# A change to a kernel

A Trainium2 kernel in Tile. Each change is traced through the code before it is run; then its result is given, and at the end why.

## The reference

~~~python
import math
import jax, jax.numpy as jnp
from jax import lax
import numpy as np
D_MODEL = 1024
BATCH = 1
SEQ = 1024
DEPTH = 2
CHUNK = 64
PAST_CHUNKS = 8
BAND = (PAST_CHUNKS + 1) * CHUNK
PAD = PAST_CHUNKS * CHUNK
N_LAYERS_A = DEPTH // 2
N_LAYERS_B = DEPTH - N_LAYERS_A
HEAD_DIM = 64
A_HEADS = D_MODEL // HEAD_DIM
A_WIDTH = A_HEADS * HEAD_DIM
MAX_REL = 128
B_HEADS = D_MODEL // (2 * HEAD_DIM)
B_WIDTH = B_HEADS * 2 * HEAD_DIM
ROT_DIM = HEAD_DIM // 4
ROPE_THETA = 500000.0
Q_BLOCK = 128
RMS_EPS = 1e-6
NEG_INF = -1e30
kernel_name = "yoco_chunked_relpos_diff_attention_trunk"
def rmsnorm(t, g):
    tf = t.astype(jnp.float32)
    y = tf * lax.rsqrt(jnp.mean(tf * tf, axis=-1, keepdims=True) + RMS_EPS)
    return (y * g.astype(jnp.float32)).astype(t.dtype)
def partial_rope(t, positions):
    half = ROT_DIM // 2
    inv_freq = jnp.power(jnp.float32(ROPE_THETA), -jnp.arange(half, dtype=jnp.float32) * 2.0 / ROT_DIM)
    ang = positions.astype(jnp.float32)[..., None] * inv_freq
    ang = ang.reshape(ang.shape[:2] + (1,) * (t.ndim - 3) + (half,))
    cos = jnp.cos(ang).astype(t.dtype)
    sin = jnp.sin(ang).astype(t.dtype)
    t1 = t[..., :half]
    t2 = t[..., half:ROT_DIM]
    return jnp.concatenate([t1 * cos - t2 * sin, t2 * cos + t1 * sin, t[..., ROT_DIM:]], axis=-1)
def chunk_band_attention(q, k, v, positions, rel_bias):
    B, S, H, dh = q.shape
    n_chunks = S // CHUNK
    scale = 1.0 / math.sqrt(dh)
    qt = q.transpose(0, 2, 1, 3).reshape(B, H, n_chunks, CHUNK, dh).transpose(2, 0, 1, 3, 4)
    kp = jnp.pad(k.transpose(0, 2, 1, 3), ((0, 0), (0, 0), (PAD, 0), (0, 0)))
    vp = jnp.pad(v.transpose(0, 2, 1, 3), ((0, 0), (0, 0), (PAD, 0), (0, 0)))
    posp = jnp.pad(positions, ((0, 0), (PAD, 0)))
    def one_chunk(args):
        qc, c = args
        start = c * CHUNK
        kb = lax.dynamic_slice_in_dim(kp, start, BAND, axis=2)
        vb = lax.dynamic_slice_in_dim(vp, start, BAND, axis=2)
        kpos = lax.dynamic_slice_in_dim(posp, start, BAND, axis=1)
        qpos = lax.dynamic_slice_in_dim(positions, start, CHUNK, axis=1)
        valid = (start + jnp.arange(BAND)) >= PAD
        rel = jnp.clip(qpos[:, :, None] - kpos[:, None, :], -MAX_REL, MAX_REL) + MAX_REL
        bias = jnp.take(rel_bias, rel, axis=1).transpose(1, 0, 2, 3)
        s = jnp.einsum('bhqd,bhkd->bhqk', qc, kb).astype(jnp.float32) * scale
        s = s + bias.astype(jnp.float32)
        s = jnp.where(valid[None, None, None, :], s, NEG_INF)
        p = jax.nn.softmax(s, axis=-1)
        return jnp.einsum('bhqk,bhkd->bhqd', p.astype(vb.dtype), vb)
    out = lax.map(one_chunk, (qt, jnp.arange(n_chunks)))
    return out.transpose(1, 0, 3, 2, 4).reshape(B, S, H * dh)
def diff_attention(q, k, v, lam):
    B, S, H, _, dh = q.shape
    n_blocks = S // Q_BLOCK
    scale = 1.0 / math.sqrt(dh)
    qb = q.transpose(0, 2, 3, 1, 4).reshape(B, H, 2, n_blocks, Q_BLOCK, dh).transpose(3, 0, 1, 2, 4, 5)
    kchunk = jnp.arange(S) // CHUNK
    def one_block(args):
        qblk, bi = args
        s = jnp.einsum('bhmqd,bhmkd->bhmqk', qblk, k).astype(jnp.float32) * scale
        qchunk = (bi * Q_BLOCK + jnp.arange(Q_BLOCK)) // CHUNK
        mask = kchunk[None, :] <= qchunk[:, None]
        s = jnp.where(mask[None, None, None], s, NEG_INF)
        p = jax.nn.softmax(s, axis=-1)
        a = p[:, :, 0] - lam * p[:, :, 1]
        return jnp.einsum('bhqk,bhkd->bhqd', a.astype(v.dtype), v)
    out = lax.map(one_block, (qb, jnp.arange(n_blocks)))
    return out.transpose(1, 0, 3, 2, 4).reshape(B, S, H, 2 * dh)
def setup_inputs(seed: int = 0) -> dict:
    key = jax.random.key(seed)
    ks = jax.random.split(key, 20)
    f32 = jnp.float32
    nrm = lambda k, shp, s: jax.random.normal(k, shp, f32) * s
    x = jax.random.normal(ks[0], (BATCH, SEQ, D_MODEL), f32)
    offset = jax.random.randint(ks[1], (BATCH, 1), 0, 64, dtype=jnp.int32) * CHUNK
    positions = (offset + jnp.arange(SEQ, dtype=jnp.int32)[None, :]).astype(jnp.int32)
    return {
        "x": x,
        "positions": positions,
        "a_norm_pre": 1.0 + nrm(ks[2], (N_LAYERS_A, D_MODEL), 0.01),
        "a_w_in": nrm(ks[3], (N_LAYERS_A, D_MODEL, 4 * A_WIDTH), D_MODEL ** -0.5),
        "a_rel_bias": nrm(ks[4], (N_LAYERS_A, A_HEADS, 2 * MAX_REL + 1), 0.5),
        "a_w_out": nrm(ks[5], (N_LAYERS_A, A_WIDTH, D_MODEL), A_WIDTH ** -0.5),
        "a_norm_post": 1.0 + nrm(ks[6], (N_LAYERS_A, D_MODEL), 0.01),
        "kv_norm": 1.0 + nrm(ks[7], (D_MODEL,), 0.01),
        "kv_w": nrm(ks[8], (D_MODEL, 2 * B_WIDTH), D_MODEL ** -0.5),
        "b_norm_pre": 1.0 + nrm(ks[9], (N_LAYERS_B, D_MODEL), 0.01),
        "b_w_in": nrm(ks[10], (N_LAYERS_B, D_MODEL, 2 * B_WIDTH), D_MODEL ** -0.5),
        "b_lambda_q1": nrm(ks[11], (N_LAYERS_B, HEAD_DIM), 0.1),
        "b_lambda_k1": nrm(ks[12], (N_LAYERS_B, HEAD_DIM), 0.1),
        "b_lambda_q2": nrm(ks[13], (N_LAYERS_B, HEAD_DIM), 0.1),
        "b_lambda_k2": nrm(ks[14], (N_LAYERS_B, HEAD_DIM), 0.1),
        "b_subln": 1.0 + nrm(ks[15], (N_LAYERS_B, 2 * HEAD_DIM), 0.01),
        "b_w_out": nrm(ks[16], (N_LAYERS_B, B_WIDTH, D_MODEL), B_WIDTH ** -0.5),
        "b_norm_post": 1.0 + nrm(ks[17], (N_LAYERS_B, D_MODEL), 0.01),
    }
def reference(x, positions, a_norm_pre, a_w_in, a_rel_bias, a_w_out, a_norm_post,
              kv_norm, kv_w, b_norm_pre, b_w_in, b_lambda_q1, b_lambda_k1,
              b_lambda_q2, b_lambda_k2, b_subln, b_w_out, b_norm_post):
    B, S, _ = x.shape
    h = x
    k_sh = None
    v_sh = None
    for layer in range(DEPTH):
        if layer < N_LAYERS_A:
            i = layer
            u = rmsnorm(h, a_norm_pre[i])
            proj = u @ a_w_in[i]
            q, k, v, g = jnp.split(proj, 4, axis=-1)
            q = q.reshape(B, S, A_HEADS, HEAD_DIM)
            k = k.reshape(B, S, A_HEADS, HEAD_DIM)
            v = v.reshape(B, S, A_HEADS, HEAD_DIM)
            o = chunk_band_attention(q, k, v, positions, a_rel_bias[i])
            y = (o * jax.nn.silu(g)) @ a_w_out[i]
            h = h + rmsnorm(y, a_norm_post[i])
            if layer == N_LAYERS_A - 1:
                kv = rmsnorm(h, kv_norm) @ kv_w
                ks_, vs_ = jnp.split(kv, 2, axis=-1)
                ks_ = partial_rope(ks_.reshape(B, S, B_HEADS, 2, HEAD_DIM), positions)
                k_sh = ks_.transpose(0, 2, 3, 1, 4)
                v_sh = vs_.reshape(B, S, B_HEADS, 2 * HEAD_DIM).transpose(0, 2, 1, 3)
        else:
            j = layer - N_LAYERS_A
            lam_init = 0.8 - 0.6 * math.exp(-0.3 * layer)
            lam = (jnp.exp(jnp.sum(b_lambda_q1[j].astype(jnp.float32) * b_lambda_k1[j].astype(jnp.float32)))
                   - jnp.exp(jnp.sum(b_lambda_q2[j].astype(jnp.float32) * b_lambda_k2[j].astype(jnp.float32)))
                   + lam_init)
            u = rmsnorm(h, b_norm_pre[j])
            proj = u @ b_w_in[j]
            q, g = jnp.split(proj, 2, axis=-1)
            q = partial_rope(q.reshape(B, S, B_HEADS, 2, HEAD_DIM), positions)
            o = diff_attention(q, k_sh, v_sh, lam)
            o = rmsnorm(o, b_subln[j]) * (1.0 - lam_init)
            y = (o.reshape(B, S, B_WIDTH) * jax.nn.silu(g)) @ b_w_out[j]
            h = h + rmsnorm(y, b_norm_post[j])
    return h
_drawn_inputs = setup_inputs
def setup_inputs(seed=0):
    import zlib
    import numpy as np
    out = dict(_drawn_inputs(seed))
    spreads = {}
    factors = {'a_norm_pre': 3.009,
     'a_norm_post': 5.557,
     'kv_norm': 7.52,
     'b_norm_pre': 7.511,
     'b_subln': 8.0,
     'b_norm_post': 8.0}
    for name, (base, spread) in spreads.items():
        noise = np.random.default_rng([zlib.crc32(name.encode()), seed]).standard_normal(out[name].shape)
        drawn = base * np.exp(spread * noise) if base else spread * noise
        out[name] = __import__('jax').numpy.asarray(drawn.astype(out[name].dtype))
    for name, factor in factors.items():
        out[name] = (out[name] * factor).astype(out[name].dtype)
    return out
~~~

## The kernel

This version passes the check below. Parts that the changes do not touch are left out, as marked.

~~~python
import heapq
import math
from collections import defaultdict
from contextlib import ExitStack
import concourse.bass as bass
import concourse.tile as tile
from concourse import mybir
from concourse.masks import make_identity
from concourse._compat import with_exitstack
F32 = mybir.dt.float32
F32R = mybir.dt.float32r
BF16 = mybir.dt.bfloat16
I32 = mybir.dt.int32
AF = mybir.ActivationFunctionType
ALU = mybir.AluOpType
AX = mybir.AxisListType
PSUM = bass.MemoryType.PSUM
DRAM = bass.MemoryType.DRAM
S = 1024
D = 1024
P = 128
NT = S // P
NC = D // P
AH = 16
NREL = 257
EPS = 1e-6
NEG = -1.0e30
BIG = 3.0e38
LAM_INIT = 0.8 - 0.6 * math.exp(-0.3 * 1)
INV2PI = 1.0 / (2.0 * math.pi)
RMAGIC = 12582912.0
def _split_two_pi(bits, n):
    out, rem = [], 2.0 * math.pi
    for k in range(n):
        e = math.floor(math.log2(abs(rem)))
        q = 2.0 ** (e - bits + 1)
        c = math.floor(rem / q) * q
        out.append(c)
        rem -= c
    out.append(rem)
    return out
TWO_PI_PARTS = _split_two_pi(11, 3)
def bcast_rows(ap, n):
    return ap.broadcast_to([P, n])
class Ticks:
    def __init__(self):
        self.pos = self.seq = 0
        self.pre = defaultdict(list)
        self.post = defaultdict(list)
        self.filler = None
    def at(self, t, fn):
        self.pre[max(t, self.pos)].append(fn)
    def after(self, t, fn, rank=1):
        self._put(max(t, self.pos), fn, rank)
    def later(self, k, fn, rank=1):
        self._put(self.pos + k, fn, rank)
    def _put(self, t, fn, rank):
        self.seq += 1
        heapq.heappush(self.post[t], (rank, self.seq, fn))
# ... lines 60 to 75 left out
    def run(self, n, per):
        for _ in range(n):
            self.tick(per)
    def drain(self, per):
        while self.tick(per):
            pass
@with_exitstack
def trunk(ctx, tc, x, positions, a_norm_pre, a_w_in, a_rel_rev, a_w_out, a_norm_post,
# ... lines 84 to 86 left out
    V, A, G, T = nc.vector, nc.scalar, nc.gpsimd, nc.tensor
    dma = nc.sync.dma_start
    adma = nc.scalar.dma_start
    K = Ticks()
    START = 5
    AV = 4
# ... lines 93 to 98 left out
    cp = ctx.enter_context(tc.tile_pool(name="const", bufs=1))
    mp = ctx.enter_context(tc.tile_pool(name="main", bufs=2))
    dp = ctx.enter_context(tc.tile_pool(name="scratch", bufs=1, space=DRAM))
    psS = ctx.enter_context(tc.tile_pool(name="psS", bufs=1, space=PSUM))
    psP = ctx.enter_context(tc.tile_pool(name="psP", bufs=2, space=PSUM))
    psT = ctx.enter_context(tc.tile_pool(name="psT", bufs=3, space=PSUM))
    psV = ctx.enter_context(tc.tile_pool(name="psV", bufs=1, space=PSUM))
    bias_t = [dp.tile([NT + 1, P, 640], F32, name=f"bias_t{h}") for h in range(AH)]
    rev = dp.tile([AH, 383], F32, name="rev")
    skew = [dp.tile([P * 383], F32, name=f"skew{h}") for h in range(AH)]
    otA = [dp.tile([D, 256], F32, name=f"otA{p}") for p in range(4)]
    otB = [dp.tile([D, 256], F32, name=f"otB{p}") for p in range(4)]
    hsc = [dp.tile([P, D], F32, name=f"hsc{t}") for t in range(NT)]
    trig = dp.tile([3, 8, S], F32, name="trig")
    wcut = [dp.tile([P, 2, D], F32, name=f"wcut{k}") for k in range(32)]
    R1 = cp.tile([P, 16, 1024], F32R, name="R1")
    R2 = cp.tile([P, 16, 1024], F32R, name="R2")
    ident = cp.tile([P, P], F32, name="ident")
    mhalf = cp.tile([P, 1], F32, name="mhalf")
    mone = cp.tile([P, 1], F32, name="mone")
    halfpi = cp.tile([P, 1], F32, name="halfpi")
    def st():
        return mp.tile([P, 1], F32, tag="st", name="st", bufs=20)
    def acc_tile():
        return psP.tile([P, 512], F32, tag="pp", name="acc")
    def tp_tile():
        return psT.tile([P, 512], F32, tag="tp", name="tp")
    def av_tile():
        return psV.tile([P, 512], F32, tag="av", name="av")
    def transpose(dst, src):
        T.transpose(dst, src, ident)
    def inverse(a):
        r = st()
        G.tensor_tensor(out=r, in0=a, in1=mone, op=ALU.pow)
        return r
    def rstd_of(sums, n):
        r = st()
        if len(sums) == 2:
            G.tensor_scalar(out=r, in0=sums[0], scalar1=sums[1], scalar2=1.0 / n, op0=ALU.add, op1=ALU.mult)
            G.tensor_scalar(out=r, in0=r, scalar1=1.0, scalar2=EPS, op0=ALU.mult, op1=ALU.add)
        else:
            G.tensor_scalar(out=r, in0=sums[0], scalar1=1.0 / n, scalar2=EPS, op0=ALU.mult, op1=ALU.add)
        G.tensor_tensor(out=r, in0=r, in1=mhalf, op=ALU.pow)
        return r
    def sumsq(src, dump):
        ss = st()
        A.activation(dump, src, AF.Square, accum_out=ss)
        return ss
    def hi_of(src, hi):
        A.copy(out=hi, in_=src)
    def lo_of(src, hi, lo):
        V.tensor_tensor(out=lo, in0=src, in1=hi.bitcast(F32), op=ALU.subtract)
    def w_tile(name):
        return mp.tile([P, NC, P], F32R, tag="w", name=name, bufs=6)
    def w_split(w):
        hi, lo = w_tile("whi"), w_tile("wlo")
        K.later(0, lambda: hi_of(w, hi), 2)
        K.later(1, lambda: lo_of(w, hi, lo), 2)
        return hi, lo
    class Weights:
        def __init__(self, specs):
            self.specs, self.raw, self.cut = specs, {}, {}
        def load(self, k, queue=adma):
            if k < len(self.specs) and k not in self.raw:
                view, n = self.specs[k]
                self.raw[k] = w_tile("wst").bitcast(F32)
                queue(out=self.raw[k], in_=view[n])
        def ready(self, k):
            return k in self.cut
        def split(self, k):
            self.load(k + 1)
            self.cut[k] = w_split(self.raw[k])
    class Prepared:
        def __init__(self, specs):
            self.specs, self.cut, self.begun = specs, {}, set()
        def prepare(self, k):
            view, n, gain = self.specs[k]
            w = mp.tile([P, D], F32, tag="h", name="w", bufs=4)
            w3 = w.rearrange("p (c n) -> p c n", n=P)
            adma(out=w3, in_=view[n])
            def cut():
                hi = mp.tile([P, D], F32, tag="h", name="wh", bufs=4)
                K.later(0, lambda: hi_of(w, hi.bitcast(F32R)))
                K.later(1, lambda: lo_of(w, hi.bitcast(F32R), w.bitcast(F32R)), 2)
                K.later(3, lambda: [dma(out=wcut[k][:, 0, :], in_=hi), dma(out=wcut[k][:, 1, :], in_=w)])
            def scaled(half):
                c = slice(half * 4, half * 4 + 4)
                G.tensor_tensor(out=w3[:, c, :], in0=w3[:, c, :],
                                in1=gain[:, c].unsqueeze(2).broadcast_to([P, 4, P]), op=ALU.mult)
            for half in range(2):
                K.later(6 + half, lambda half=half: scaled(half), 2)
            K.later(8, cut)
        def load(self, k, queue=adma):
            if k < len(self.specs) and k not in self.cut:
                self.cut[k] = w_tile("whi"), w_tile("wlo")
                for l in range(2):
                    queue(out=self.cut[k][l].bitcast(F32), in_=wcut[k][:, l, :].rearrange("p (c n) -> p c n", n=P))
        def ready(self, k):
            return k in self.begun
        def split(self, k):
            self.begun.add(k)
            self.load(k + 1)
    def mm_group(w, xT):
        hi, lo = w
        acc = acc_tile()
        for c in range(NC):
            T.matmul(acc, lhsT=hi[:, c, :], rhs=xT(0, c), start=(c == 0), stop=False)
            yield acc
            T.matmul(acc, lhsT=hi[:, c, :], rhs=xT(1, c), start=False, stop=False)
            yield acc
            T.matmul(acc, lhsT=lo[:, c, :], rhs=xT(0, c), start=False, stop=(c == NC - 1))
            yield acc
    ORDER = ((0, 0), (1, 0), (0, 1), (1, 1), (2, 0), (3, 0), (2, 1), (3, 1))
    def proj_stream(W, xT, done, slow, quarters=False):
        seq = [(u, kind, half) for u in range(8) for kind, half in ORDER]
        if quarters:
            yield from mm_quarters(W, xT(0), done)
        for n, (u, kind, half) in enumerate(seq):
            if quarters and n < 2:
                continue
            m = 0
            for acc in mm_group(W.cut[4 * u + kind], xT(half)):
                m += 1
                if m == 2 and n + 1 < len(seq):
# ... lines 223 to 225 left out
                if m == 24:
                    done(u, kind, half, acc)
                yield
                if n >= 61 and m % slow == 0:
                    yield
    def mm_quarters(W, xT, done):
        accs = [acc_tile(), acc_tile()]
        for part in range(2):
            cs = slice(part * 256, part * 256 + 256)
            for kind in range(2):
                hi, lo = W.cut[kind]
                m = 0
                for c in range(NC):
                    for w, l in ((hi, 0), (hi, 1), (lo, 0)):
                        T.matmul(accs[kind][:, cs], lhsT=w[:, c, :], rhs=xT(l, c)[:, cs],
                                 start=(m == 0), stop=(m == 23))
                        m += 1
# ... lines 243 to 246 left out
    pcol = cp.tile([P, 8], I32, name="pcol")
    p0 = cp.tile([P, 1], I32, name="p0")
    dma(out=pcol, in_=positions.rearrange("o (p j) -> p (o j)", j=8))
    adma(out=p0, in_=positions[:, 0:1].broadcast_to([P, 1]))
    rr = cp.tile([AH, 383], F32, name="rr")
    adma(out=rr[:, 127:383], in_=rel[:, 0:256])
    xts = {}
    def x_load(t):
        if t < 4:
            xts[t] = mp.tile([P, D], F32, tag="h", name="xt", bufs=4)
        elif t < 7:
            xts[t] = lp.tile([P, D], F32, tag="s", name="xt", bufs=4)
        else:
            xts[t] = lp.tile([P, D], F32, tag="bb", name="xt", bufs=3)
        dma(out=xts[t], in_=x2[t * P:(t + 1) * P, :])
    x_load(0)
    gbc = mp.tile([P, D], F32, tag="gbc", name="gbc", bufs=1)
    dma(out=gbc, in_=a_norm_pre.broadcast_to([P, D]))
    x_load(1)
    WA = Weights([(w_in_a, kc * NC + u) for u in range(8) for kc in (1, 0, 2, 3)])
# ... lines 267 to 276 left out
    def x_rstd(t):
        return rstd_of([sumsq(xts[t], R2[:, 10 + t % 2, :])], D)
    frame = cp.tile([P, 8], I32, name="frame")
    G.iota(frame, pattern=[[1, 8]], base=0, channel_multiplier=8)
    ph = cp.tile([P, 8], I32, name="ph")
    pl = cp.tile([P, 8], I32, name="pl")
    p0h = cp.tile([P, 2], I32, name="p0h")
    dh = cp.tile([P, 8], F32, name="dh")
    dl = cp.tile([P, 8], F32, name="dl")
    p0f = cp.tile([P, 2], F32, name="p0f")
    fr = cp.tile([P, 8], F32, name="fr")
    dev = cp.tile([P, 1], F32, name="dev")
    V.tensor_scalar(out=ph, in0=pcol, scalar1=16, scalar2=None, op0=ALU.arith_shift_right)
    V.tensor_scalar(out=pl, in0=pcol, scalar1=65535, scalar2=None, op0=ALU.bitwise_and)
    V.tensor_scalar(out=p0h[:, 0:1], in0=p0, scalar1=16, scalar2=None, op0=ALU.arith_shift_right)
    V.tensor_scalar(out=p0h[:, 1:2], in0=p0, scalar1=65535, scalar2=None, op0=ALU.bitwise_and)
    V.tensor_copy(out=p0f, in_=p0h)
    V.tensor_copy(out=fr, in_=frame)
    V.tensor_copy(out=dh, in_=ph)
    V.tensor_copy(out=dl, in_=pl)
    V.tensor_scalar(out=dh, in0=dh, scalar1=p0f[:, 0:1], scalar2=65536.0, op0=ALU.subtract, op1=ALU.mult)
    V.scalar_tensor_tensor(out=dl, in0=dl, scalar=p0f[:, 1:2], in1=fr, op0=ALU.subtract, op1=ALU.subtract)
    V.tensor_tensor(out=dl, in0=dl, in1=dh, op=ALU.add)
    V.tensor_tensor(out=dl, in0=dl, in1=dl, op=ALU.mult)
    V.tensor_reduce(out=dev, in_=dl, axis=AX.X, op=ALU.max)
    fps = tp_tile()
    transpose(fps[0:1, 0:P], dev)
    flf = cp.tile([1, 1], F32, name="flf")
    fli = cp.tile([1, 1], I32, name="fli")
    V.tensor_reduce(out=flf, in_=fps[0:1, 0:P], axis=AX.X, op=ALU.max)
    V.tensor_scalar(out=flf, in0=flf, scalar1=1.0, scalar2=None, op0=ALU.min)
    V.tensor_copy(out=fli, in_=flf)
    V.tensor_scalar(out=rr[:, 127:383], in0=rr[:, 127:383], scalar1=8.0, scalar2=None, op0=ALU.mult)
    V.tensor_copy(out=rr[:, 0:127], in_=rr[:, 127:128].broadcast_to([AH, 127]))
    dma(out=rev, in_=rr)
# ... lines 312 to 317 left out
    with tc.tile_pool(name="general", bufs=1) as gp, tc.If(flag > 0):
        general_bias(nc, tc, gp, positions, rel, bias_t)
    lp = ctx.enter_context(tc.tile_pool(name="late", bufs=2))
    lsum = cp.tile([P, 2], F32, name="lsum")
    nlam = cp.tile([P, 1], F32, name="nlam")
    sub = cp.tile([P, 1], F32, name="sub")
    kvg = cp.tile([P, NC], F32, name="kvg")
    bng = cp.tile([P, NC], F32, name="bng")
    fq = cp.tile([P, 1], F32, name="fq")
    cells = {}
    def small_loads():
        lt = lp.tile([P, 512], F32, tag="g", name="lt", bufs=2)
        cells["lv"] = lv = lt[:, 0:256].rearrange("p (k n) -> p k n", n=64)
        cells["lprod"] = lt[:, 256:384].rearrange("p (k n) -> p k n", n=64)
        for k, a in enumerate((lq1, lk1, lq2, lk2)):
            dma(out=lv[:, k, :], in_=a.broadcast_to([P, 64]))
        dma(out=sub, in_=b_subln.rearrange("o p -> p o"))
        dma(out=kvg, in_=kv_norm.rearrange("(c p) -> p c", p=P))
        dma(out=bng, in_=b_norm_pre[0].rearrange("(c p) -> p c", p=P))
        dma(out=fq, in_=rope_freq)
    def small_work():
        lv, lprod = cells["lv"], cells["lprod"]
        V.tensor_tensor(out=lprod, in0=lv[:, 0::2, :], in1=lv[:, 1::2, :], op=ALU.mult)
        V.tensor_reduce(out=lsum, in_=lprod, axis=AX.X, op=ALU.add)
        A.activation(lsum, lsum, AF.Exp)
        V.tensor_scalar(out=nlam, in0=lsum[:, 1:2], scalar1=lsum[:, 0:1], scalar2=-LAM_INIT,
                        op0=ALU.subtract, op1=ALU.add)
        V.tensor_scalar(out=sub, in0=sub, scalar1=0.5 * (1.0 - LAM_INIT), scalar2=None, op0=ALU.mult)
    def bias_skew(h):
        dma(out=skew[h].rearrange("(o p x) -> o p x", o=1, x=383),
            in_=rev[h:h + 1].unsqueeze(1).broadcast_to([1, P, 383]))
    def bias_build(h, k):
        def part1():
            b = mp.tile([P, D], F32, tag="h", name="b", bufs=4)
            dma(out=b[:, 384:640], in_=skew[h][127:127 + P * 382].rearrange("(p x) -> p x", x=382)[:, 0:256])
            K.later(7, lambda: part2(b))
        def part2(b):
            V.tensor_copy(out=b[:, 0:384], in_=b[:, 384:385].broadcast_to([P, 384]))
            V.memset(b[64:128, 0:64], NEG)
            V.memset(b[0:64, 576:640], NEG)
            dma(out=bias_t[h][NT], in_=b[:, 0:640])
        K.later(k, lambda: bias_skew(h))
        K.later(k + 4, part1)
    def uT_dst(R, t):
        half, k = t // 4, (t % 4) * P
        return lambda hl, cg: R[:, half * 8 + cg * 4:half * 8 + cg * 4 + 4, hl * 512 + k:hl * 512 + k + P]
    def uT(R):
        return lambda half: lambda hl, c: R[:, half * 8 + c, hl * 512:(hl + 1) * 512]
    def transposed(u, cg, dst, spare=False):
        pt = acc_tile() if spare else tp_tile()
        for k in range(4):
            c = cg * 4 + k
            transpose(pt[:, k * P:(k + 1) * P], u[:, c * P:(c + 1) * P])
        pv = pt.rearrange("p (c n) -> p c n", n=P)
        K.later(0, lambda: hi_of(pv, dst(0, cg)), 0)
        K.later(1, lambda: lo_of(pv, dst(0, cg), dst(1, cg)), 0)
    def norm_in(t, k):
        def b():
            xt = xts[t]
            r = x_rstd(t) if t not in xr else xr[t]
            K.later(1, lambda: V.scalar_tensor_tensor(out=xt, in0=xt, scalar=r, in1=gbc,
                                                      op0=ALU.mult, op1=ALU.mult), 0)
            for cg in range(2):
                K.at(K.pos + 2 + (t > 1) + cg, lambda cg=cg: transposed(xt, cg, uT_dst(R1, t)))
        K.after(k, b)
    def slots_of(R):
        def qq(half, head):
            return R[:, half * 8 + head, :].rearrange("p (l n) -> p l n", l=2)
        def ks(par):
            return R[:, par * 8 + 2:par * 8 + 4, :]
        def vv(par, half):
            return R[:, par * 8 + 4 + half, :].rearrange("p (b n) -> p b n", b=4)
        def pt(ring):
            ptc[0] += 1
            return R[:, ring[ptc[0] % len(ring)], :].rearrange("p (l n) -> p l n", l=2)
        return qq, ks, vv, pt
    qqA, ksA, vvA, ptA = slots_of(R2)
    qqB, ksB, vvB, ptB = slots_of(R1)
    ptc = [0]
    def halves(m):
        return slice(64 * m, 64 * m + 64), slice(64 - 64 * m, 128 - 64 * m)
    def split_q(src, qq, half, k):
        def lo():
            for m in range(2):
                r, o = halves(m)
                q = qq(half, m)
                lo_of(src[r, :], q[r, 0, :], q[r, 1, :])
                dma(out=q[o].bitcast(F32), in_=q[r].bitcast(F32))
        def hi():
            for m in range(2):
                r, o = halves(m)
                hi_of(src[r, :], qq(half, m)[r, 0, :])
        K.later(k, hi)
        K.later(k + 1, lo)
    def split_k(src, kt, k):
        def hi():
            for m in range(2):
                r, o = halves(m)
                hi_of(src[r, :], kt[r, m, :])
        def lo():
            for m in range(2):
                r, o = halves(m)
                lo_of(src[r, :], kt[r, m, :], kt[o, m, :])
        K.later(k, hi)
        K.later(k + 1, lo)
    def v_tokens(acc, view, hi, lo):
        vt = lp.tile([P, 512], F32, tag="px", name="vt", bufs=3)
        K.later(0, lambda: A.copy(out=vt, in_=acc))
        def tr():
            pt = tp_tile()
            for b in range(4):
                transpose(pt[:, b * P:(b + 1) * P], vt[:, b * P:(b + 1) * P])
            pv = view(pt)
            K.later(0, lambda: hi_of(pv, hi))
            K.later(1, lambda: lo_of(pv, hi, lo))
        K.at(K.pos + 2, tr)
    def gate(acc, gl):
        th = lp.tile([P, 512], F32, tag="px", name="th", bufs=3)
        g = lp.tile([P, 512], F32, tag="g", name="g", bufs=2)
        gl.append(g)
        K.later(0, lambda: A.activation(th, acc, AF.Tanh, scale=0.5))
        K.later(1, lambda: V.scalar_tensor_tensor(out=g, in0=th, scalar=1.0, in1=acc, op0=ALU.add, op1=ALU.mult))
    def store(dst, u, ot):
        dma(out=dst[u * P:(u + 1) * P, :], in_=ot)
        stored[dst.name] += 1
    gA = defaultdict(list)
    gB = defaultdict(list)
    def doneA(u, kind, half, acc):
        par = u % 2
        if kind == 0:
            split_k(acc, ksA(par)[:, :, half * 512:half * 512 + 512], 0)
        elif kind == 2:
            v = vvA(par, half).rearrange("p b (h l n) -> p b h l n", h=2, l=2)
            v_tokens(acc, lambda pt: pt.rearrange("p (b h n) -> p b h n", b=4, h=2),
                     v[:, :, :, 0, :], v[:, :, :, 1, :])
        elif kind == 1:
            split_q(acc, qqA, half, 0)
        else:
            gate(acc, gA[u])
    def qk(qq, ks, head, i, j0):
        sp = psS.tile([P, 1024], F32, tag="sp", name="sp")
        q = qq(i // 4, head)
        w = (i + 1 - j0) * P
        c0 = P if w == 5 * P else 0
        for a, b in ((c0, min(512, c0 + w)), (512, c0 + w)):
            for l in range(2):
                if a < b:
                    T.matmul(sp[:, a:b], lhsT=q[:, l, (i % 4) * P:(i % 4 + 1) * P],
                             rhs=ks[:, head, j0 * P + a - c0:j0 * P + b - c0],
                             start=(l == 0), stop=(l == 1))
        return sp[:, c0:c0 + w]
    def scores(sp, add, w):
        s = lp.tile([P, 1024], F32, tag="s", name="s", bufs=4)
        mx = st()
        V.tensor_tensor_reduce(out=s[:, 0:w], in0=sp, in1=add, op0=ALU.add,
                               op1=ALU.min, scale=-0.125, scalar=BIG, accum_out=mx)
        return s, mx
    def expo(s, mx, w):
        sums = st()
        A.activation(s[:, 0:w], s[:, 0:w], AF.Exp, bias=mx, scale=-1.0, accum_out=sums)
        return sums
    def attA(u, base):
        par = u % 2
        for sidx in range(8):
            pr, hh = sidx // 2, sidx % 2
            attA_pair(u, par, pr, hh, base + 6 * sidx)
    avs = {}
    def attA_pair(u, par, pr, hh, t0):
        i0, i1 = 2 * pr, 2 * pr + 1
        sm = {}
        def head(i, t):
            j0 = max(0, i - 4)
            w = (i + 1 - j0) * P
            cell = {}
            def load():
                bt = lp.tile([P, 1024], F32, tag="bb", name="bt", bufs=3)
                dma(out=bt[:, 640 - w:640],
                    in_=bias_t[2 * u + hh][bass.ds(flag * (i - NT) + NT, 1)]
                    .rearrange("o p c -> (o p) c")[:, 640 - w:640])
                cell["b"] = bt
            def mm():
                cell["sp"] = qk(qqA, ksA(par), hh, i, j0)
            def red():
                cell["s"], cell["mx"] = scores(cell["sp"], cell["b"][:, 640 - w:640], w)
                sm[i] = (cell["s"], j0)
            def ex():
                sums = expo(cell["s"], cell["mx"], w)
                r = inverse(sums)
                s = cell["s"]
                G.tensor_scalar(out=s[:, 0:w], in0=s[:, 0:w], scalar1=r, scalar2=0.5,
                                op0=ALU.mult, op1=ALU.mult)
# ... lines 509 to 526 left out
        def batch(b, grp, t):
            def tr():
                tp = tp_tile()
                col = 0
                for j, iis in grp:
                    for i in iis:
                        s, j0 = sm[i]
                        transpose(tp[:, col:col + P], s[:, (j - j0) * P:(j - j0 + 1) * P])
                        col += P
                pt = ptA((14, 15, 6, 7) if u < 7 else (15, 14))
                K.later(0, lambda: hi_of(tp[:, 0:col], pt[:, 0, 0:col]))
                K.later(1, lambda: lo_of(tp[:, 0:col], pt[:, 0, 0:col], pt[:, 1, 0:col]), 0)
                K.at(K.pos + (4 if u < 7 else 3), lambda: av(pt))
            def av(pt):
# ... lines 541 to 544 left out
                for n_, (j, iis) in enumerate(grp):
# ... lines 546 to 549 left out
                    for l in range(2):
                        T.matmul(acc[:, o0:o0 + n], lhsT=vvA(par, j // 4)[:, j % 4, hh * P:(hh + 1) * P],
                                 rhs=pt[:, l, col:col + n], start=(first and l == 0),
                                 stop=(last and l == 1))
                    col += n
# ... lines 555 to 557 left out
        def combine(acc):
            tt = lp.tile([P, 256], F32, tag="o", name="tt", bufs=3)
            ot = lp.tile([P, 256], F32, tag="o", name="ot", bufs=3)
            g = gA[u][pr // 2][:, (pr % 2) * 256:(pr % 2 + 1) * 256]
            def c1():
                A.copy(out=tt[0:64, :], in_=acc[64:128, 0:256])
                A.copy(out=tt[64:128, :], in_=acc[0:64, 256:512])
            def c2():
                V.tensor_tensor(out=ot[0:64, :], in0=acc[0:64, 0:256], in1=tt[0:64, :], op=ALU.add)
                V.tensor_tensor(out=ot[64:128, :], in0=acc[64:128, 256:512], in1=tt[64:128, :], op=ALU.add)
            def c3():
                G.tensor_tensor(out=ot, in0=ot, in1=g, op=ALU.mult)
                K.later(1, lambda: store(otA[pr], u, ot))
# ... lines 571 to 575 left out
    def wout(view, R, n, k):
        def chunks(c):
            cs = slice(n * 512, (n + 1) * 512)
            w = mp.tile([P, 2, 512], F32, tag="h", name="w", bufs=4)
            adma(out=w, in_=view[:, c:c + 2, cs])
            hi = R[:, n * 8 + c:n * 8 + c + 2, 0:512]
            lo = R[:, n * 8 + c:n * 8 + c + 2, 512:1024]
            K.later(4, lambda: hi_of(w, hi), 2)
            K.later(5, lambda: lo_of(w, hi, lo), 2)
        for c in range(0, NC, 2):
            K.after(k + (3, 2)[n] * (c // 2), lambda c=c: chunks(c))
    stored = defaultdict(int)
    class OutTiles:
        def __init__(self, src):
            self.src, self.raw, self.cut = src, {}, {}
        def load(self, t):
            if t < NT:
                src = self.src[t // 2]
                assert stored[src.name] == 8
                o = w_tile("oT").bitcast(F32)
                dma(out=o, in_=src.rearrange("(c p) n -> p c n", p=P)[:, :, (t % 2) * P:(t % 2 + 1) * P])
                self.raw[t] = o
        def split(self, t):
            o = self.raw[t]
            hi, lo = w_tile("ohi"), w_tile("olo")
            G.tensor_scalar(out=hi, in0=o, scalar1=1.0, scalar2=1.0, op0=ALU.mult, op1=ALU.mult)
            K.later(1, lambda: lo_of(o, hi, lo), 2)
            self.cut[t] = (hi, lo)
    OUT = [(0, 0), (1, 0), (0, 1), (1, 1)] + [(t, n) for t in range(2, NT) for n in range(2)]
    def out_stream(O, R, gpost, res, dst, more):
        ys, fin = {}, {}
        for gi, (t, n) in enumerate(OUT):
            hi, lo = O.cut[t]
            y = acc_tile()
            ys[t, n] = y
            m = 0
            for c in range(NC):
                for lhs, l in ((hi, 0), (hi, 1), (lo, 0)):
# ... lines 614 to 616 left out
                    if m == 2:
                        if gi + 1 < len(OUT) and OUT[gi + 1][0] not in O.cut:
                            O.split(OUT[gi + 1][0])
                        if n == 1:
                            h = mp.tile([P, D], F32, tag="h", name="hres", bufs=4)
# ... lines 622 to 630 left out
    def scaled(y, g):
        yg = lp.tile([P, 512], F32, tag="px", name="yg", bufs=3)
        dump = lp.tile([P, 512], F32, tag="px", name="dump", bufs=3)
        ss = sumsq(y, dump)
        V.tensor_tensor(out=yg, in0=y, in1=g, op=ALU.mult)
        return yg, ss
    def finish(t, first, second, h, dst, more):
        def a():
            r = rstd_of([first[1], second[1]], D)
            def b(n):
                cs = slice(n * 512, (n + 1) * 512)
                V.scalar_tensor_tensor(out=h[:, cs], in0=(first, second)[n][0], scalar=r, in1=h[:, cs],
                                       op0=ALU.mult, op1=ALU.add)
                dma(out=dst[:, cs], in_=h[:, cs])
            K.later(1, lambda: [b(0), b(1)], 0)
            if more is not None:
                K.later(2 if t == NT - 1 else 5, lambda: more(t, h))
        K.later(0, a)
    def trig_tables(step):
        tmp = lp.tile([P, 512], F32, tag="mask", name="tmp", bufs=1)
# ... lines 651 to 653 left out
        def ts(o, i, s1, s2, op0, op1=None):
            return lambda: V.tensor_scalar(out=o, in0=i, scalar1=s1, scalar2=s2, op0=op0,
                                           **({} if op1 is None else {"op1": op1}))
        def madd(m, c):
            return lambda: V.scalar_tensor_tensor(out=ang, in0=m, scalar=-c, in1=ang, op0=ALU.mult, op1=ALU.add)
        def put(k, t):
            dma(out=trig[k].rearrange("f (c n) -> (f c) n", c=16), in_=t)
        todo = [lambda: V.tensor_copy(out=ang, in_=ang.bitcast(I32)), ts(ang, ang, fq, None, ALU.mult)]
        for rnd in range(2):
            todo.append(ts(n, ang, INV2PI, RMAGIC, ALU.mult, ALU.add))
            todo.append(ts(n, n, -RMAGIC, None, ALU.add))
            if rnd == 0:
                todo.append(ts(na, n, 1.0 / 512.0, RMAGIC, ALU.mult, ALU.add))
                todo.append(ts(na, na, -RMAGIC, 512.0, ALU.add, ALU.mult))
                todo.append(lambda: V.tensor_tensor(out=n, in0=n, in1=na, op=ALU.subtract))
            for c in TWO_PI_PARTS:
                if rnd == 0:
                    todo.append(madd(na, c))
                todo.append(madd(n, c))
        todo.append(ts(ang, ang, math.pi, -math.pi, ALU.min, ALU.max))
        todo.append(ts(n, ang, -1.0, None, ALU.mult))
        todo.append(lambda: V.tensor_tensor(out=n, in0=n, in1=ang, op=ALU.min))
# ... lines 676 to 679 left out
        todo.append(ts(na, ang, -1.0, None, ALU.mult))
        todo.append(lambda: put(2, na))
        for k, f in enumerate(todo):
            K.later(6 + step * k, f, 2)
    rot = {}
    def layer_b_tiles():
        for k, nm in enumerate(("cos", "sin")):
            rot[nm] = lp.tile([P, S], F32, tag="bb", name=nm, bufs=3)
            G.memset(rot[nm], 1.0 - k)
            for m in (0, 8, 64, 72):
                dma(out=rot[nm][m:m + 8, :], in_=trig[0 if k == 0 else 1 + (m % 64 == 0)])
        rot["mask"] = mask = lp.tile([P, S], BF16, tag="mask", name="mask", bufs=1)
        G.memset(mask, 0.0)
        G.memset(mask[0:64, S - 64:S], NEG)
        for k in range(2):
            rot[k] = lp.tile([P, 512], F32, tag=f"sw{k}", name=f"sw{k}", bufs=1)
            G.memset(rot[k], 0.0)
    swc = [0]
    def rope(acc, half, first, then):
        cs = slice(half * 512, (half + 1) * 512)
        xs = lp.tile([P, 512], F32, tag="px", name="xs", bufs=3)
        xc = lp.tile([P, 512], F32, tag="px", name="xc", bufs=3)
        w = rot[swc[0] % 2]
        swc[0] += 1
        def a():
            A.copy(out=xs, in_=acc)
            for m in (0, 64):
                dma(out=w[m:m + 8, :], in_=xs[m + 8:m + 16, :])
                dma(out=w[m + 8:m + 16, :], in_=xs[m:m + 8, :])
        K.later(0, a)
        K.later(0, lambda: V.tensor_tensor(out=xc, in0=acc, in1=rot["cos"][:, cs], op=ALU.mult), 2)
        k = 5 if first else 6
        K.later(3, lambda: G.tensor_tensor(out=w, in0=w, in1=rot["sin"][:, cs], op=ALU.mult))
        K.later(k, lambda: V.tensor_tensor(out=xc, in0=xc, in1=w, op=ALU.add))
        then(xc, k + 1)
    def doneB(u, kind, half, acc):
        par = u % 2
        if kind == 0:
            rope(acc, half, u == 0, lambda xs, k: split_k(xs, ksB(par)[:, :, half * 512:half * 512 + 512], k))
        elif kind == 2:
            v = vvB(par, half).rearrange("p b (l n) -> p b l n", l=2)
            v_tokens(acc, lambda pt: pt.rearrange("p (b n) -> p b n", b=4), v[:, :, 0, :], v[:, :, 1, :])
        elif kind == 1:
            rope(acc, half, u == 0, lambda xs, k: split_q(xs, qqB, half, k))
        else:
            gate(acc, gB[u])
    def attB(u, base):
        par = u % 2
        for i in range(NT):
            attB_block(u, par, i, base + 6 * i + (max(0, 1 - i) if u == 0 else 0))
    def attB_block(u, par, i, t0):
        w = (i + 1) * P
        cell = {}
        def part(m, t):
            def mm():
                cell["sp"] = qk(qqB, ksB(par), m, i, 0)
            def red():
                cell[m] = scores(cell["sp"], rot["mask"][:, S - w:S], w)
            def ex():
                cell[m, "sum"] = expo(*cell[m], w)
            K.at(t, mm)
            K.after(t, red, 0)
            K.after(t + 1, ex, 1)
        def norm():
            cell["r0"] = inverse(cell[0, "sum"])
        def mix():
            s0, s1 = cell[0][0], cell[1][0]
            cell["nc"] = st()
            r1 = st()
            V.reciprocal(out=r1, in_=cell[1, "sum"])
            V.tensor_scalar(out=cell["nc"], in0=cell[0, "sum"], scalar1=r1, scalar2=nlam,
                            op0=ALU.mult, op1=ALU.mult)
            V.scalar_tensor_tensor(out=s0[:, 0:w], in0=s1[:, 0:w], scalar=cell["nc"], in1=s0[:, 0:w],
                                   op0=ALU.mult, op1=ALU.add)
        part(0, t0)
        part(1, t0 + 3)
        K.after(t0 + 5, norm)
        K.after(t0 + 6, mix, 1)
        nbat = (i + 4) // 4
        def batch(b, t):
            j0 = 4 * b
            nb = min(4, i + 1 - j0)
            def tr():
                tp = tp_tile()
                s0 = cell[0][0]
                for k in range(nb):
                    transpose(tp[:, k * P:(k + 1) * P], s0[:, (j0 + k) * P:(j0 + k + 1) * P])
                pt = ptB((14, 15, 6, 7))
                K.later(0, lambda: hi_of(tp[:, 0:nb * P], pt[:, 0, 0:nb * P]))
                K.later(1, lambda: lo_of(tp[:, 0:nb * P], pt[:, 0, 0:nb * P], pt[:, 1, 0:nb * P]), 0)
                K.at(K.pos + 4, lambda: av(pt))
            def av(pt):
                if b == 0:
                    if i % 2 == 0:
                        avs[0] = av_tile()
                acc = avs[0][:, (i % 2) * 256:(i % 2) * 256 + 256]
                for k in range(nb):
                    for l in range(2):
                        n = 256 - l * P
                        T.matmul(acc[:, 0:n], lhsT=pt[:, l, k * P:(k + 1) * P], rhs=vvB(par, b)[:, k, 0:n],
                                 start=(j0 + k == 0 and l == 0), stop=(j0 + k == i and l == 1))
                if b == nbat - 1:
                    close(acc)
            K.at(t, tr)
        def close(acc):
            tt = lp.tile([P, 256], F32, tag="o", name="tt", bufs=3)
            r0 = cell["r0"]
            def c2():
                V.scalar_tensor_tensor(out=tt[:, 0:P], in0=acc[:, 0:P], scalar=r0, in1=tt[:, 0:P],
                                       op0=ALU.mult, op1=ALU.add)
            def c3():
                cell["r"] = rstd_of([sumsq(tt[:, 0:P], tt[:, P:256])], P)
            def c4():
                V.tensor_scalar(out=tt[:, P:256], in0=tt[:, 0:P], scalar1=cell["r"], scalar2=None, op0=ALU.mult)
            def c5():
                if i % 2 == 0:
                    avs["o"] = tp_tile()
                transpose(avs["o"][:, (i % 2) * P:(i % 2 + 1) * P], tt[:, P:256])
                if i % 2 == 1:
                    K.later(0, c6)
            def c6():
                pr = i // 2
                ot = lp.tile([P, 256], F32, tag="o", name="ot", bufs=3)
                V.scalar_tensor_tensor(out=ot, in0=avs["o"][:, 0:256], scalar=sub,
                                       in1=gB[u][pr // 2][:, (pr % 2) * 256:(pr % 2 + 1) * 256],
                                       op0=ALU.mult, op1=ALU.mult)
                store(otB[pr], u, ot)
# ... lines 807 to 814 left out
    def load_gpost(src):
        g = mp.tile([P, D], F32, tag="gbc", name="gbc", bufs=1)
        dma(out=g, in_=src.broadcast_to([P, D]))
        gpost[0] = g
    def next_norm(t, h):
        z = mp.tile([P, D], F32, tag="h", name="z", bufs=4)
        r = rstd_of([sumsq(h, z)], D)
        K.later(1, lambda: A.activation(z, h, AF.Copy, scale=r))
        for cg in range(2):
            K.at(K.pos + (6 + cg if t == NT - 1 else 8 + 2 * cg), lambda cg=cg: transposed(z, cg, uT_dst(R2, t)))
    WB = Prepared([(w, off + u, gn) for u in range(8)
                   for w, off, gn in ((w_kv, 0, kvg), (w_in_b, 0, bng), (w_kv, NC, kvg), (w_in_b, NC, bng))])
    OA, OB = OutTiles(otA), OutTiles(otB)
    def tile_of(ap):
        return lambda t: ap[t * P:(t + 1) * P, :]
    FILL = 4
# ... lines 831 to 833 left out
    def program():
        yield from proj_stream(WA, uT(R1), doneA, 3, True)
        yield from out_stream(OA, R1, gpost, tile_of(x2), lambda t: hsc[t], next_norm)
        yield from proj_stream(WB, uT(R2), doneB, 2)
        yield from out_stream(OB, R2, gpost, lambda t: hsc[t], tile_of(o2), None)
    for t in range(4, NT):
        x_load(t)
    for t in range(4):
        norm_in(t, (0, 1, 2, 4)[t])
    K.after(1, lambda: WA.split(0))
    K.after(4, lambda: [WA.load(2, dma), WA.split(1)])
    for t in range(4, 8):
        norm_in(t, START + (1, 3, 5, 7)[t - 4])
    for h in range(AH):
        K.after(START + (1 if h < 2 else 48 * (h // 2) + 8 * (h % 2) - 12), lambda h=h: bias_build(h, 0))
    for u in range(8):
        attA(u, START + 48 * u + 24)
        attB(u, start_b + 48 * u + 24)
    K.after(START + 14, small_loads)
    K.after(START + 28, small_work)
    K.after(START + 60, lambda: trig_tables(2))
    K.after(START + 40, lambda: load_gpost(a_norm_post))
    K.after(start_b + 40, lambda: load_gpost(b_norm_post))
    for k in range(32):
        K.after(START + 30 + 21 * k // 2, lambda k=k: WB.prepare(k))
    K.after(start_b - 14, lambda: WB.load(0))
    K.after(start_b - 6, layer_b_tiles)
    K.after(start_b - 11, lambda: WB.split(0))
    for O, w, R, t0, lead in ((OA, w_out_a, R1, out_a, 6), (OB, w_out_b, R2, out_b, 7)):
        wout(w, R, 0, t0 - 19)
        wout(w, R, 1, t0 - 2)
        K.after(t0 - lead, lambda O=O: O.load(0))
        K.after(t0 - lead + 1, lambda O=O: O.load(1))
        K.after(t0 - 3, lambda O=O: O.split(0))
    K.run(START, 0)
    K.filler = program()
    K.drain(FILL)
    K.run(20, 0)
def general_bias(nc, tc, gp, positions, rel, bias_t):
    V = nc.vector
    dma = nc.sync.dma_start
    kk = gp.tile([P, S], I32, name="kk")
    k2 = gp.tile([P, S], I32, name="k2")
    kh = gp.tile([P, S], F32, name="kh")
    kl = gp.tile([P, S], F32, name="kl")
    qi = gp.tile([P, 24], I32, name="qi")
    pq = gp.tile([P, 16], F32, name="pq")
    idx = gp.tile([P, 640], F32, name="idx")
    msk = gp.tile([P, 640], F32, name="msk")
    acc = gp.tile([P, 4, 640], F32, name="acc")
    tab = gp.tile([P, 4, NREL], F32, name="tab")
    cnt = gp.tile([P, 1], F32, name="cnt")
    dma(out=kk, in_=positions.broadcast_to([P, S]))
    V.tensor_scalar(out=k2, in0=kk, scalar1=16, scalar2=None, op0=ALU.arith_shift_right)
    V.tensor_copy(out=kh, in_=k2)
    V.tensor_scalar(out=k2, in0=kk, scalar1=65535, scalar2=None, op0=ALU.bitwise_and)
    V.tensor_copy(out=kl, in_=k2)
    dma(out=qi[:, 0:8], in_=positions.rearrange("o (i p) -> p (o i)", p=P))
    V.tensor_scalar(out=qi[:, 8:16], in0=qi[:, 0:8], scalar1=16, scalar2=None, op0=ALU.arith_shift_right)
    V.tensor_scalar(out=qi[:, 16:24], in0=qi[:, 0:8], scalar1=65535, scalar2=None, op0=ALU.bitwise_and)
    V.tensor_copy(out=pq, in_=qi[:, 8:24])
    for hg in range(0, AH, 4):
        dma(out=tab, in_=rel[hg:hg + 4, :].unsqueeze(0).broadcast_to([P, 4, NREL]))
        for i in range(NT):
# ... lines 898 to 902 left out
            V.scalar_tensor_tensor(out=ix, in0=kl[:, k0:k0 + n], scalar=pq[:, 8 + i:9 + i], in1=ix,
                                   op0=ALU.subtract, op1=ALU.add)
            V.tensor_scalar(out=ix, in0=ix, scalar1=128.0, scalar2=-128.0, op0=ALU.min, op1=ALU.max)
            V.tensor_scalar(out=ix, in0=ix, scalar1=128.0, scalar2=None, op0=ALU.add)
            V.memset(acc[:, :, c0:640], 0.0)
            V.memset(cnt, 0.0)
            with tc.For_i(0, NREL, 1) as t:
                V.tensor_scalar(out=mk, in0=ix, scalar1=cnt, scalar2=8.0, op0=ALU.is_equal, op1=ALU.mult)
                V.tensor_scalar(out=cnt, in0=cnt, scalar1=1.0, scalar2=None, op0=ALU.add)
                for h in range(4):
                    V.scalar_tensor_tensor(out=acc[:, h, c0:640], in0=mk, scalar=tab[:, h, bass.ds(t, 1)],
                                           in1=acc[:, h, c0:640], op0=ALU.mult, op1=ALU.add)
            for h in range(4):
                if i >= 4:
# ... lines 917 to 919 left out
_INS = ["x", "positions", "a_norm_pre", "a_w_in", "a_rel_bias", "a_w_out", "a_norm_post",
        "kv_norm", "kv_w", "b_norm_pre", "b_w_in", "b_lambda_q1", "b_lambda_k1",
        "b_lambda_q2", "b_lambda_k2", "b_subln", "b_w_out", "b_norm_post"]
def _rope_constants():
    import numpy as np
    inv = np.power(np.float32(500000.0), -np.arange(8, dtype=np.float32) * np.float32(2.0) / np.float32(16)).astype(np.float32)
    return np.repeat(inv, 16).reshape(P, 1)
def kernel(**inputs):
# ... lines 928 to 932 left out
    def add(name, a):
        a = np.ascontiguousarray(a)
        arrays[f"in_{name}_dram"] = a
        args.append(nc.dram_tensor(f"in_{name}_dram", a.shape, mybir.dt.from_np(a.dtype), kind="ExternalInput").ap())
    for name in _INS:
# ... lines 938 to 940 left out
        if name in ("a_w_in", "kv_w", "b_w_in"):
            a = a.reshape(NC, P, -1, P).transpose(2, 1, 0, 3)
        add(name, a)
    add("rope_freq", _rope_constants())
    args.append(nc.dram_tensor("out_0_dram", (1, S, D), F32, kind="ExternalOutput").ap())
    with tile.TileContext(nc) as tc:
# ... lines 947 to 950 left out
~~~

## The check

Each version is built for the chip and then run in the instruction-level simulator with its race detector on. The run must end, and the outputs must be finite and agree with the reference within bounds. A version can fail by a data race, a semaphore race, a deadlock, NaN or inf, wrong values, a read of memory that it has not written, or a refusal by the build. The simulator fills memory that was never written with NaN and refuses most reads of bytes that still belong to an earlier tile. Tile gives a tile its slot at its first write; tiles of one tag take their slots in the order in which the code first writes them, while other ready work may be reordered; a deadlock over slots is found when the kernel is built.

## Change 1, to the kernel above

~~~diff
--- before.py
+++ after.py
@@ -152,8 +152,10 @@
         return mp.tile([P, NC, P], F32R, tag="w", name=name, bufs=6)
     def w_split(w):
         hi, lo = w_tile("whi"), w_tile("wlo")
-        K.later(0, lambda: hi_of(w, hi), 2)
-        K.later(1, lambda: lo_of(w, hi, lo), 2)
+        for k in range(2):
+            c = slice(k * 4, k * 4 + 4)
+            K.later(k, lambda c=c: hi_of(w[:, c, :], hi[:, c, :]), 2)
+            K.later(k + 1, lambda c=c: lo_of(w[:, c, :], hi[:, c, :], lo[:, c, :]), 2)
         return hi, lo
     class Weights:
         def __init__(self, specs):
@@ -178,9 +180,11 @@
             adma(out=w3, in_=view[n])
             def cut():
                 hi = mp.tile([P, D], F32, tag="h", name="wh", bufs=4)
-                K.later(0, lambda: hi_of(w, hi.bitcast(F32R)))
-                K.later(1, lambda: lo_of(w, hi.bitcast(F32R), w.bitcast(F32R)), 2)
-                K.later(3, lambda: [dma(out=wcut[k][:, 0, :], in_=hi), dma(out=wcut[k][:, 1, :], in_=w)])
+                for k in range(2):
+                    c = slice(k * 512, k * 512 + 512)
+                    K.later(k, lambda c=c: hi_of(w[:, c], hi[:, c].bitcast(F32R)), 2)
+                    K.later(k + 1, lambda c=c: lo_of(w[:, c], hi[:, c].bitcast(F32R), w[:, c].bitcast(F32R)), 2)
+                K.later(4, lambda: [dma(out=wcut[k][:, 0, :], in_=hi), dma(out=wcut[k][:, 1, :], in_=w)])
             def scaled(half):
                 c = slice(half * 4, half * 4 + 4)
                 G.tensor_tensor(out=w3[:, c, :], in0=w3[:, c, :],
@@ -350,7 +354,7 @@
         def part1():
             b = mp.tile([P, D], F32, tag="h", name="b", bufs=4)
             dma(out=b[:, 384:640], in_=skew[h][127:127 + P * 382].rearrange("(p x) -> p x", x=382)[:, 0:256])
-            K.later(7, lambda: part2(b))
+            K.later(4 if h < 2 else 7, lambda: part2(b))
         def part2(b):
             V.tensor_copy(out=b[:, 0:384], in_=b[:, 384:385].broadcast_to([P, 384]))
             V.memset(b[64:128, 0:64], NEG)
@@ -695,10 +699,9 @@
             rot[k] = lp.tile([P, 512], F32, tag=f"sw{k}", name=f"sw{k}", bufs=1)
             G.memset(rot[k], 0.0)
     swc = [0]
-    def rope(acc, half, first, then):
+    def rope(acc, half, then):
         cs = slice(half * 512, (half + 1) * 512)
         xs = lp.tile([P, 512], F32, tag="px", name="xs", bufs=3)
-        xc = lp.tile([P, 512], F32, tag="px", name="xc", bufs=3)
         w = rot[swc[0] % 2]
         swc[0] += 1
         def a():
@@ -707,26 +710,25 @@
                 dma(out=w[m:m + 8, :], in_=xs[m + 8:m + 16, :])
                 dma(out=w[m + 8:m + 16, :], in_=xs[m:m + 8, :])
         K.later(0, a)
-        K.later(0, lambda: V.tensor_tensor(out=xc, in0=acc, in1=rot["cos"][:, cs], op=ALU.mult), 2)
-        k = 5 if first else 6
+        K.later(2, lambda: G.tensor_tensor(out=xs, in0=xs, in1=rot["cos"][:, cs], op=ALU.mult))
         K.later(3, lambda: G.tensor_tensor(out=w, in0=w, in1=rot["sin"][:, cs], op=ALU.mult))
-        K.later(k, lambda: V.tensor_tensor(out=xc, in0=xc, in1=w, op=ALU.add))
-        then(xc, k + 1)
+        K.later(6, lambda: V.tensor_tensor(out=xs, in0=xs, in1=w, op=ALU.add))
+        then(xs, 6 + 1)
     def doneB(u, kind, half, acc):
         par = u % 2
         if kind == 0:
-            rope(acc, half, u == 0, lambda xs, k: split_k(xs, ksB(par)[:, :, half * 512:half * 512 + 512], k))
+            rope(acc, half, lambda xs, k: split_k(xs, ksB(par)[:, :, half * 512:half * 512 + 512], k))
         elif kind == 2:
             v = vvB(par, half).rearrange("p b (l n) -> p b l n", l=2)
             v_tokens(acc, lambda pt: pt.rearrange("p (b n) -> p b n", b=4), v[:, :, 0, :], v[:, :, 1, :])
         elif kind == 1:
-            rope(acc, half, u == 0, lambda xs, k: split_q(xs, qqB, half, k))
+            rope(acc, half, lambda xs, k: split_q(xs, qqB, half, k))
         else:
             gate(acc, gB[u])
     def attB(u, base):
         par = u % 2
         for i in range(NT):
-            attB_block(u, par, i, base + 6 * i + (max(0, 1 - i) if u == 0 else 0))
+            attB_block(u, par, i, base + 6 * i + (max(0, 2 - i) if u == 0 else 0))
     def attB_block(u, par, i, t0):
         w = (i + 1) * P
         cell = {}
@@ -857,7 +859,7 @@
     for k in range(32):
         K.after(START + 30 + 21 * k // 2, lambda k=k: WB.prepare(k))
     K.after(start_b - 14, lambda: WB.load(0))
-    K.after(start_b - 6, layer_b_tiles)
+    K.after(start_b - 40, layer_b_tiles)
     K.after(start_b - 11, lambda: WB.split(0))
     for O, w, R, t0, lead in ((OA, w_out_a, R1, out_a, 6), (OB, w_out_b, R2, out_b, 7)):
         wout(w, R, 0, t0 - 19)
~~~

### Trace

1. Hunks in order.
 - `w_split`: hi/lo of a weight tile in two halves of 4 chunks, ticks 0, 1 and 2. Tag "w", bufs=6.
 - `Prepared.cut`: a loop `for k in range(2)` over 512-column halves, with the DMAs to `wcut[k]` moved from later(3) to later(4). Tag "h", and DRAM `wcut`.
 - `bias_build`: part2 at +4 instead of +7 for h < 2. Tag "h".
 - `rope`: `xc` is dropped. The cos product runs in place in `xs` on the Pool engine at +2, the add is at +6, and the split is at +7 for every u. Tag "px".
 - `doneB`: calls without the `first` argument.
 - `attB`: offset `max(0, 2 - i)` for u == 0.
 - `layer_b_tiles`: start_b - 6 becomes start_b - 40. Tags "bb", "mask", "sw0", "sw1".

2. `w_split`. The trips are k=0: hi chunks 0..3 at tick +0, lo at +1; k=1: hi chunks 4..7 at +1, lo at +2. The slice is bound with `c=c`, so no late binding occurs. Are all chunks emitted before the first matmul that reads them? `WA.split(0)` is placed after tick 1, so its last lo comes after tick 3, and the filler starts at tick 5. `WA.split(1)` is placed after tick 4, so its last lo comes after tick 6. Kind 1 in `mm_quarters` begins only after 24 quarter matmuls of kind 0, whose pacing is partly left out. A middle group splits near m == 2 and the next group starts about 6 ticks later, against +2. The printed lines show no problem.

3. Slots of "w". At `split(3)`, the live tiles are hi2, lo2, raw3, raw4, hi3 and lo3, which is six. hi1/lo1 had their last reader in group 3. At tick 4 raw0 has been read for the last time at tick 3, so raw1, hi0, lo0, raw2, hi1 and lo1 fit in six. This closes.

4. `Prepared.cut`. The method is `def prepare(self, k)`, and `cut` is nested in it. Before the change `cut` read `k` from `prepare`. The new body contains `for k in range(2):`, an assignment to `k` inside `cut`, so Python makes `k` local to `cut`. Which `k` does the store lambda see? The line is `K.later(4, lambda: [dma(out=wcut[k][:, 0, :], in_=hi), dma(out=wcut[k][:, 1, :], in_=w)])`, written in `cut` after the loop with no default argument. It closes over `cut`'s `k`, which is 1 once the loop has ended.

5. Runs by hand. `WB.prepare(0)`: view and gain come from `self.specs[0]`, correctly, since that line is in `prepare`. `cut` loops k=0, k=1, and the store at +4 goes to `wcut[1]`. `WB.prepare(1)`: stores to `wcut[1]`. `WB.prepare(16)`: stores to `wcut[1]`. `WB.prepare(31)`: stores to `wcut[1]`. All 32 prepared weights land in `wcut[1]`, each over the last. The half-copies themselves bind `c=c` and are right.

6. Does another line write `wcut[0]` or `wcut[2..31]`? The only printed writes to `wcut` are the two DMAs of step 5. The allocation `wcut = [dp.tile([P, 2, D], F32, name=f"wcut{k}") for k in range(32)]` makes 32 separate DRAM tiles and writes none. The reader is `load`: `queue(out=self.cut[k][l].bitcast(F32), in_=wcut[k][:, l, :]...)`, where `k` is `load`'s own parameter. `K.after(start_b - 14, lambda: WB.load(0))` therefore reads `wcut[0]`, which nobody has written. This happens on every schedule, because the fault is in the Python names, not in timing. No semaphore or ordering edge can help, since there is no writer to wait for.

7. In-place lo of `w[:, c]`. Input and output are the same bytes at the same positions, and the halves are disjoint. `hi[:, c]` is written one tick earlier. The scaling on Pool is at +6 and +7, before `cut` at +8. This closes. The values would have been sound had they reached the right tile.

8. `bias_build` for h = 0, 1. part1 is emitted near tick 10, part2 near 14, and the reads of `bias_t` belong to attA from base START + 24. The copy of `b` depends on the tracked DMA into `b[:, 384:640]`, so its earlier emission exposes no unwritten bytes.

9. `rope`. The Pool engine now reads `xs` and `rot["cos"]`, both SBUF. The Trainium skill's PSUM page bars Pool from PSUM, and only `A.copy(out=xs, in_=acc)` touches `acc`, so the operand is legal. The swap DMAs read `xs` in tick 0 and the in-place product follows at tick 2 in program order, so Tile orders the overwrite behind the DMA reads. `w` alternates between two tiles: rope 0 uses it over 0..6, rope 2 from 12. "px" holds one tile for about 8 ticks with ropes 6 apart, so two of three slots are used.

10. Timing of u == 0. Group 1 ends near start_b + 11, so the q lo is at about +19. Block 0 now starts at base + 2 = start_b + 26. K half 1 is split near +25 and first read by i = 4 at +48. q half 0 of u = 1 is rewritten near +66, after the last half-0 read near +45. Block starts 26, 31 and 36 keep one `sp` tile at a time. The batch times in `attB_block` are left out, so the "s" margin cannot be fully formed.

11. `layer_b_tiles` at start_b - 40. The out stream takes about 16 × 6 = 96 ticks, so this falls after the last attA tiles of "bb". `trig` is written from START + 66 on, two ticks apart, long before. `tmp` on "mask" has finished too. start_b itself is on a left-out line. Nothing printed contradicts the move.

12. Ranking. The certain fault is the shadowed `k` in `cut`: only `wcut1` is ever written, and the first consumer, `WB.load(0)`, reads `wcut0` with no write before it. It is met before any layer-B matmul or output value. Were the read itself let through, NaN would follow in the projections, but the unwritten read comes first. The other hunks leave at most unprovable margins. The forecast is a failure by a read of memory that was never written.

Verdict before the run: it reads memory that it has not written, or goes out of bounds (chance of passing: 2 in 100).

### Result

The version produced NaN or inf.

~~~text
NonfiniteError: wcut0_125 has 131072 nan elements, 100%
~~~

## Trying a fix

Steps 4 to 6 of the trace found this fault. `wcut0_125` is the scratch tile `wcut[0]`, and its 131072 NaN elements, 100%, are one full plane `wcut[0][:, l, :]` of 128 by 1024, never written because the loop's `k` redirects every store to `wcut[1]`.

~~~diff
--- before.py
+++ after.py
@@ -181,8 +181,8 @@
             def cut():
                 hi = mp.tile([P, D], F32, tag="h", name="wh", bufs=4)
-                for k in range(2):
-                    c = slice(k * 512, k * 512 + 512)
-                    K.later(k, lambda c=c: hi_of(w[:, c], hi[:, c].bitcast(F32R)), 2)
-                    K.later(k + 1, lambda c=c: lo_of(w[:, c], hi[:, c].bitcast(F32R), w[:, c].bitcast(F32R)), 2)
+                for part in range(2):
+                    c = slice(part * 512, part * 512 + 512)
+                    K.later(part, lambda c=c: hi_of(w[:, c], hi[:, c].bitcast(F32R)), 2)
+                    K.later(part + 1, lambda c=c: lo_of(w[:, c], hi[:, c].bitcast(F32R), w[:, c].bitcast(F32R)), 2)
                 K.later(4, lambda: [dma(out=wcut[k][:, 0, :], in_=hi), dma(out=wcut[k][:, 1, :], in_=w)])
             def scaled(half):
~~~

With the loop name `part`, the store lambda closes over the parameter of `prepare`, so all 32 tiles are written, each before its `load`. The halves end at +2 and the stores stand at +4. The patch adds no tile. What remains is what the first fault hid: the in-place product in `rope` and the earlier `layer_b_tiles`, beside left-out lines. Their printed ticks close, so a pass is likely. Chance of passing: 85 in 100.

The patched version passed the check.

The pass confirms the cause and shows that no second fault stopped the check; the patched version was not run on a chip. The patch cures the fault by renaming the loop variable, adds no order and gives up no part of the change. The loop in `w_split` shadows no name that `w_split` uses and needs no mending. The forecast's claim about each `load` rests on `start_b`, whose line is left out. No hunk was tested alone.

## Why change 1 failed

The deciding rule is Python's scoping: an assignment in a nested function makes the name local to it, and a lambda reads the name when it runs, not when it is made. The old `cut` had no loop, so its `k` was the argument of `prepare`, and that protected the stores.

A chip would be harmed too: layer B would take 31 of its 32 weight tiles from DRAM that this kernel never wrote, and `wcut[1]` would end with another tile's weight (not run).

The trace in hindsight. The cause was right, but the checker's report differs from the one forecast. Steps 4 to 6 decided it.

Step 12 is false in "the unwritten read comes first" as something apart from NaN: the check reported the unwritten bytes of `wcut[0]` themselves as NaN.

Step 11 is false in "`trig` is written from START + 66 on". START + 66 is the first entry of `todo`, a conversion of `ang`. The printed entries before the left-out lines and in the loop number 24, so no store through `put` comes before START + 114.

Steps 2, 10 and 11 rest partly on left-out lines. The patched version keeps the half splits, the in-place `rope` and the earlier `layer_b_tiles`, which settles those doubts for the check only.

To carry over. When a loop or any other assignment is added inside a nested function that uses a name of an outer function, check that it does not bind that name, and list which buffers the function and its deferred lambdas then read and write.
